# A change to a kernel

A Trainium2 kernel in raw Bass. Each change is traced through the code before it is run; then its result is given, and at the end why.

## The inputs

From the reference program:

~~~python
D_MODEL = 1024
BATCH = 1
SEQ = 512
DEPTH = 2
CHUNK = 64
LEFT_CHUNKS = 8
BAND_CHUNKS = LEFT_CHUNKS + 1
N_HEADS = 16
HEAD_DIM = D_MODEL // N_HEADS
REL_CLIP = 128
LRU_WIDTH = ((4 * D_MODEL // 3 + 127) // 128) * 128
N_LRU_BLOCKS = 16
LRU_BLOCK = LRU_WIDTH // N_LRU_BLOCKS
LRU_C = 8.0
CONV_WIDTH = 4
D_FF = 4 * D_MODEL
N_A_LAYERS = DEPTH // 2
N_B_LAYERS = DEPTH - N_A_LAYERS
EPS = 1e-6
PLE_DIM = 256
HEAD_DIM_2 = 64
DA_HEADS = 4
DA_V = 2 * HEAD_DIM_2
DA_QK = DA_HEADS * 2 * HEAD_DIM_2
DA_WIDTH = DA_HEADS * DA_V
MLA_HEADS = 8
MLA_NOPE = 64
MLA_ROPE = 32
MLA_V = 64
MLA_Q_RANK = 256
MLA_KV_RANK = 128
MLA_WIDTH = MLA_HEADS * MLA_V
SW_HEADS = 8
SW_KV_HEADS = 2
SW_GROUP = SW_HEADS // SW_KV_HEADS
SW_WINDOW = 128
SW_WIDTH = SW_HEADS * HEAD_DIM_2
N_BRANCHES = 3
REL_BUCKETS = 32
REL_MAX_DIST = 128
BIAS_HEADS = DA_HEADS + SW_HEADS
Q_BLOCK = 128
ROPE_THETA = 10000.0
NEG = -1e30
IN_TOTAL = sum(IN_SIZES)
_drawn_inputs = setup_inputs
def setup_inputs(seed=0):
    out = dict(first_inputs(seed))
    for name, value in second_inputs(seed + 1).items():
        if name != "x":
            out[name + "_2"] = value
    return out
def setup_inputs(seed=0):
    import zlib
    import numpy as np
    out = dict(_drawn_inputs(seed))
    spreads = {}
    factors = {'lru_gate_a_b': 8.0,
     'lru_gate_x_b': 8.0,
     'kv_norm_g': 5.972,
     'kv_ada_b': 7.373,
     'k_norm_g': 8.0,
     'q_norm_g': 8.0,
     'rel_bias': 3.472,
     'rel_bias_2': 2.78,
     'da_lambda_2': 4.979,
     'da_subln_2': 18.399,
     'mla_q_norm_2': 8.0,
     'mla_kv_norm_2': 3.44,
     'sw_sinks_2': 35.405,
     'norm_post_2': 3.658}
    for name, (base, spread) in spreads.items():
        noise = np.random.default_rng([zlib.crc32(name.encode()), seed]).standard_normal(out[name].shape)
        drawn = base * np.exp(spread * noise) if base else spread * noise
        out[name] = __import__('jax').numpy.asarray(drawn.astype(out[name].dtype))
    for name, factor in factors.items():
        out[name] = (out[name] * factor).astype(out[name].dtype)
    return out
~~~

## The kernel

This version passes the check below. Parts that the changes do not touch are left out, as marked.

~~~python
from contextlib import ExitStack, contextmanager
import math
import numpy as np
import concourse.bass as bass
from concourse import mybir
F32 = mybir.dt.float32
F32R = mybir.dt.float32r
I32 = mybir.dt.int32
ALU = mybir.AluOpType
ACT = mybir.ActivationFunctionType
AX = mybir.AxisListType.X
P = 128
T = 512
D = 1024
KD = D // P
NT = T // P
W = 1408
KW = W // P
# ... lines 19 to 23 left out
HD = 64
# ... lines 25 to 54 left out
class Lane:
    def __init__(self, name, eng, sem, plan):
        self.name, self.e, self.sem, self.plan = name, eng, sem, plan
# ... lines 58 to 68 left out
    def done(self, ins, ev):
        ins.then_inc(self.sem, 1)
        if self.in_loop is None:
            self.total += 1
        else:
            self.local += 1
        self.plan["events"][ev] = (self.name, self.total + self.local, self.in_loop)
def build(nc, io, plan, counted):
    ctx = ExitStack()
    with ctx:
        def sb(name, shape, dt=F32):
            return ctx.enter_context(nc.sbuf_tensor(name, shape, dt))
        def sem(name):
            return ctx.enter_context(nc.semaphore(name))
        h = sb("h", [P, KD, T])
        xh, xl = sb("xh", [P, KD, T], F32R), sb("xl", [P, KD, T], F32R)
        bh, bl = sb("bh", [P, KW, T], F32R), sb("bl", [P, KW, T], F32R)
        bC, bD, bT = sb("bC", [P, KW, T]), sb("bD", [P, KW, T]), sb("bT", [P, KW, T])
# ... lines 87 to 98 left out
        ps = [ctx.enter_context(nc.psum_tensor(f"ps{b}", [P, T], F32)) for b in range(8)]
# ... lines 100 to 102 left out
        s_raw = [sem(f"s_raw{p}") for p in range(2)]
        s_hi, s_lo = sem("s_hi"), sem("s_lo")
        s_unit = sem("s_unit")
        s_bank = [sem(f"s_bank{b}") for b in range(8)]
        s_par = sem("s_par")
        s_cst = sem("s_cst")
        s_crow = sem("s_crow")
        s_x = [sem(f"s_x{k}") for k in range(4)]
        s_a0 = [sem(f"s_a0{k}") for k in range(ADA_FIRST)]
        s_ada = [sem(f"s_ada{k}") for k in range(5)]
        s_aux = sem("s_aux")
        s_bias = sem("s_bias")
        s_out = sem("s_out")
        s_apart = sem("s_apart")
        s_ready = sem("s_ready")
        s_score = sem("s_score")
        s_sread = sem("s_sread")
        s_nm = sem("s_nm")
        s_exp = sem("s_exp")
        s_w = sem("s_w")
        s_t = sem("s_t")
# ... lines 124 to 129 stand in the diff
            return vec[:, VEC[name] + k:VEC[name] + k + n]
        def vdyn(name, k, n=1):
            return vec[:, bass.ds(VEC[name] + k, n)]
        def program(L):
# ... lines 134 to 140 left out
            def need(ev, it=None):
                who, value, in_loop = counted["events"].get(ev, ("dve", 1, None))
                if in_loop is not None:
                    value = value + (L.i if it is None else it) * counted["per_iteration"][in_loop]
                e.wait_ge(sems[who], value)
# ... lines 146 to 149 left out
            def split(u0, it, q):
                p, k = place(u0, it, q)
                if act:
                    e.wait_ge(s_raw[p], 16 * (k + 1))
                    e.wait_ge(s_unit, 2 * k + p - 1)
                    e.activation(wh[p][:], raw[p][:], ACT.Copy).then_inc(s_hi, 1)
# ... lines 156 to 198 left out
            def apart():
                e.sem_inc(s_apart, 1)
# ... lines 201 to 204 left out
            def ada_bias(a, n, src=None):
                if isinstance(a, int):
                    dst, bias = mod[:, a:a + n], v("ada_b", a, n)
                else:
                    dst, bias = mod[:, bass.ds(a, n)], vdyn("ada_b", a, n)
# ... lines 210 to 293 left out
            def square(s, k, src, sq, wait):
                if act:
                    wait()
# ... lines 297 to 302 left out
            def idle_passes(k, bank=5):
                def run():
                    if pe:
                        for _ in range(k):
                            e.matmul(ps[bank][:], bh[:, 0, 0:P], bh[:, 1, :], start=True, stop=True)
# ... lines 308 to 317 left out
            def rstd_of(s, n, width, sq, between=(lambda: None, lambda: None), late=lambda: None):
                root, part = sm[:, 0:NT], sm[:, NT:2 * NT]
# ... lines 320 to 325 left out
                    done(e.tensor_copy(part, ps[6][:, 0:NT]), s + "copy")
# ... lines 327 to 407 left out
            def split_second(u):
                p, k = place(u, 0, 0)
                if act:
                    e.wait_ge(s_unit, u - 1)
                    e.activation(wh[p][:, 4:8, :], raw[p][:, 4:8, :], ACT.Copy).then_inc(s_hi, 1)
                if dve:
                    e.wait_ge(s_hi, u + 1)
                    e.tensor_tensor(wl[p][:, 4:8, :], raw[p][:, 4:8, :], wh[p][:, 4:8, :].bitcast(F32), ALU.subtract).then_inc(s_lo, 1)
# ... lines 416 to 468 left out
            if pe:
                for s_ in (*s_bank, s_score):
                    e.sem_inc(s_, 1)
                for s_ in (s_sread, s_exp, s_t, s_pt, s_pv, s_o):
                    e.sem_inc(s_, 2)
# ... lines 474 to 549 left out
            if act:
                for q in range(2):
                    e.wait_ge(s_raw[q], 16)
                    e.activation(wh[q][:], raw[q][:], ACT.Copy).then_inc(s_hi, 1)
            if dve:
# ... lines 555 to 557 left out
                for q in range(2):
                    e.wait_ge(s_hi, q + 1)
                    e.tensor_tensor(wl[q][:], raw[q][:], wh[q][:].bitcast(F32), ALU.subtract).then_inc(s_lo, 1)
# ... lines 561 to 631 left out
            def gelu_of(j, n):
# ... lines 633 to 654 left out
                if dve:
                    need(f"A{j}th")
                    e.scalar_tensor_tensor(bC[:, j, :], x2, 1.0, ps[bk][:], ALU.add, ALU.mult).then_inc(s_bank[bk], 1)
# ... lines 658 to 841 left out
            def mlp(s, g2, ada0, nxt, between, early=None):
# ... lines 843 to 846 left out
                for c in range(N_FF):
                    for n in range(2 * KD):
                        up, i, q = n < KD, 2 * KD * c + n, n % 2
                        bk, used = i % 4, b[i % 4] + i // 4
                        ev = f"{s}{c}"
# ... lines 852 to 919 left out
            def norm_mod(s, n, src_cols, gain, region, fresh=None):
                sh, sc = src_cols
# ... lines 922 to 929 left out
            def copy_out(bank, used, dst):
                if act:
                    e.activation(dst, ps[bank][:], ACT.Copy).then_inc(s_bank[bank], 1)
# ... lines 933 to 941 left out
            def by_block(ap):
                return ap.rearrange("p (i f) -> p i f", i=NT)
# ... lines 944 to 967 left out
                            done(e.scalar_tensor_tensor(x, ps[2 + m][:, 0:st["nk"]], st["scale"][m], st["bias"][m], ALU.mult, ALU.add), f"{s}{n}st{m}")
# ... lines 969 to 1118 left out
            N = KD * NT
# ... lines 1120 to 1130 left out
            def value_turn(j):
                b = j % 2
                turn_tile(f"V{j}", b, BK[b], lambda i: raw_v[:, P * i:P * i + P], lambda: None)
                if dve:
                    need(f"V{j}tt")
                    e.tensor_copy(v_tok(j), by_block(ps[b][:])).then_inc(s_bank[b], 1)
# ... lines 1137 to 1149 left out
            for n in range(N):
                j, i = n // NT, n % NT
                nk = P * (i + 1)
                steps.append(dict(
                    q=[bT[HD * m:HD * m + HD, j, P * i:P * i + P] for m in range(2)],
                    k=[bC[HD * m:HD * m + HD, j, 0:nk] for m in range(2)], nk=nk,
                    ready=(lambda j=j: first_step(j)) if i == 0 else (lambda: None),
# ... lines 1157 to 1304 left out
            C_RQ, C_RK, C_SSQ, C_NEG, C_SUB, C_ES, C_CF, C_JUNK = 704, 708, 712, 728, 744, 746, 754, 756
            col = lambda c, n=1: crow[:, c:c + n]
            diagonal = crow[:, 576:704]
            NARROW, WIDE = [0, 1], [2, 3, 4, 5, 0, 1]
            ring, pool_of_banks = [0], [NARROW]
            def banks(which):
                ring[0], pool_of_banks[0] = 0, which
# ... lines 1312 to 1329 left out
            class Unit:
                def __init__(self, kind, name, dst=None, wait=None, k=0, gates=None, first=False, last=False, ready=None):
                    self.kind, self.name, self.dst, self.wait = kind, name, dst, wait
                    self.k, self.gates, self.first, self.last, self.ready = k, gates, first, last, ready
                    self.u, self.at = 0, []
            last_add = [None]
            def unit_half(it, part):
# ... lines 1337 to 1342 left out
                if pe:
# ... lines 1344 to 1347 left out
                    if it.kind == "sum":
                        e.wait_ge(s_bank[bank], used + 1)
                        for kt in range(4):
                            o = it.dst + kt
                            if part == 0 and it.ready:
                                need(f"{it.ready}hi{kt}")
                                need(f"{it.ready}lo{kt}")
                            mm = mm3(ps[bank][:], p, 4 * part + kt, bh[:, o, :], bl[:, o, :], kt == 0, kt == 3)
                        if part == 0:
                            done(mm, it.name + "half")
                    else:
                        if part == 0:
                            e.wait_ge(s_bank[bank], used + 1)
                        for kt in range(KD // 2 * part, KD // 2 * (part + 1)):
                            if it.ready:
                                need(f"{it.ready}hi{kt}")
                                need(f"{it.ready}lo{kt}")
                            mm = mm3(ps[bank][:], p, kt, xh[:, kt, :], xl[:, kt, :], kt == 0, kt == KD - 1)
                    if part:
                        mm.then_inc(s_unit, 1)
# ... lines 1368 to 1373 stand in the diff
                if dve:
                    if m == 0:
                        need(it.name + "half")
                    else:
                        unit_read(it.u, 0, 0)
                    out_of(g)
                    if last_add[0]:
                        need(last_add[0])
                    e.scalar_tensor_tensor(y if it.first else bT[:, 10, :], g.dst, 1.0, ps[bank][:], ALU.add, ALU.mult)\
# ... lines 1383 to 1387 left out
            def unit_out(it, sums_first=0, low_later=False):
                for m in range(sums_first) if it.kind == "sum" else ():
                    sum_out(it, m)
                bank, used = it.at[0]
                src = ps[bank][:]
                if act:
                    unit_read(it.u, 0, 0)
                    if it.wait:
                        it.wait()
                if it.kind == "copy" and act:
# ... lines 1398 to 1403 stand in the diff
                    if dve:
                        need(it.name + "th")
                        e.scalar_tensor_tensor(it.dst, bD[:, 10, :], 1.0, src, ALU.add, ALU.mult).then_inc(s_bank[bank], 1)
                if it.kind == "low":
                    if act:
                        done(e.activation(bC[:, 7 + it.k, :], src, ACT.Square), it.name + "sq")
                        done(e.activation(bh[:, 8 + it.k, :], src, ACT.Copy, scale=it.dst), it.name + "hi")
                    if dve:
                        need(it.name + "hi")
                        e.scalar_tensor_tensor(bl[:, 8 + it.k, :], src, it.dst, bh[:, 8 + it.k, :].bitcast(F32),
# ... lines 1414 to 1419 stand in the diff
                    y, at = bT[:, it.k + m, :], Y_AT[it.k + m]
                    if act:
                        need(f"{it.name}y{m}")
                        done(e.activation(bh[:, at, :], y, ACT.Copy, scale=0.5), f"{it.last}hi{it.k + m}")
                    if dve:
                        need(f"{it.last}hi{it.k + m}")
                        done(e.scalar_tensor_tensor(bl[:, at, :], y, 0.5, bh[:, at, :].bitcast(F32), ALU.mult, ALU.subtract),
                             f"{it.last}lo{it.k + m}")
            def fill(halves, k, state):
                out = []
                for it, part in halves[state[0]:state[0] + k]:
                    unit_half(it, part)
                    if part:
                        out.append(it)
                state[0] += k
                return out
            def halves_of(items):
                return [(it, part) for it in items for part in range(2)]
            def whole_unit(it):
                for part in range(2):
                    unit_half(it, part)
                unit_out(it, 2 if it.last else 1)
            Y_AT = [4, 5, 6, 7, 8, 9, 10, 0]
            def da_pair(s, q, k, bias, v_rows, sc, pt, o_rows):
                nm, rs, ri = (lambda n, m, c=c: sm[:, c + 2 * (n % 4) + m:c + 2 * (n % 4) + m + 1] for c in (SNG, SSM, SIN))
                nk = lambda n: P * (n % NT + 1)
                def scores(n):
                    if pe:
                        i = n % NT
# ... lines 1449 to 1457 stand in the diff
                            need(f"{s}{n}sc{m}")
                            if n >= 2:
                                need(f"{s}{n - 2}w" if m else f"{s}{n - 2}t")
                            x = sc(n, m)[:, 0:nk(n)]
                            done(e.scalar_tensor_tensor(x, ps[2 + m][:, 0:nk(n)], HD ** -0.5, bias(n // NT)[:, T - nk(n):T],
# ... lines 1463 to 1465 left out
                def exponentials(n):
                    if act:
                        for m in range(2):
                            need(f"{s}{n}mx{m}")
                            x = sc(n, m)[:, 0:nk(n)]
                            done(e.activation(x, x, ACT.Exp, bias=nm(n, m), accum_out=rs(n, m)), f"{s}{n}ex{m}")
                def combine(n):
                    if dve:
                        c, cf = 2 * (n % 4), col(C_CF + n % 2)
                        need(f"{s}{n}ex1")
                        done(e.reciprocal(sm[:, SIN + c:SIN + c + 2], sm[:, SSM + c:SSM + c + 2]), f"{s}{n}ri")
                        need(f"{s}{n}ri")
                        if n >= 2:
                            need(f"{s}{n - 2}w")
                        done(e.scalar_tensor_tensor(cf, ri(n, 1), sm[:, SLN + 2:SLN + 3], rs(n, 0), ALU.mult, ALU.mult), f"{s}{n}cf")
                        need(f"{s}{n}cf")
                        x = sc(n, 0)[:, 0:nk(n)]
                        done(e.scalar_tensor_tensor(x, sc(n, 1)[:, 0:nk(n)], cf, x, ALU.mult, ALU.add), f"{s}{n}w")
# ... lines 1484 to 1516 left out
                return scores, maximum, exponentials, combine, turn, turned, values, results
            def low_pair(s, steps, sc, pt):
# ... lines 1519 to 1525 left out
                def row(n, m):
                    nk = steps[n]["nk"]
                    return sc(n, 0)[:, nk * m:nk * m + nk] if whole(n) else sc(n, m)[:, 0:nk]
                def scores(n):
                    st = steps[n]
                    if pe:
                        st["ready"]()
                        for m in range(2):
# ... lines 1534 to 1545 stand in the diff
                        return
                    for m in range(2):
                        need(f"{s}{n}sc{m}")
                        x = ps[2 + m][:, 0:nk]
                        if st["low"]:
# ... lines 1551 to 1553 left out
                        else:
# ... lines 1555 to 1557 left out
                            done(e.scalar_tensor_tensor(row(n, m), x, HD ** -0.5, st["bias"][m], ALU.mult, ALU.add), f"{s}{n}st{m}")
                    if st["low"]:
                        need(f"{s}{n}rm1")
                        done(e.tensor_scalar(nm(n, 0, 2), nm(n, 0, 2), st["scale"], None, ALU.mult), f"{s}{n}mx")
                    else:
                        need(f"{s}{n}st1")
                        x = sc(n, 0)[:, 0:2 * nk].rearrange("p (m k) -> p m k", m=2)
# ... lines 1565 to 1658 left out
            def gates_and_sums(name, base, tiles, ready, first=False, last=False):
                g, sums = [], []
                for m in range(KD):
                    earlier = [x for x in g if x.dst is tiles[m]]
                    by = sums[g.index(earlier[-1]) // 2] if earlier else None
                    wait = (lambda by=by, c=g.index(earlier[-1]) % 2: out_of(by, c)) if by else None
                    g.append(Unit("gate", f"{name}g{m}", tiles[m], wait))
# ... lines 1666 to 1672 left out
            for l in range(2):
# ... lines 1674 to 1724 left out
                if dve:
                    dl = crow[:, 256 * l:256 * l + 256].rearrange("p (a d) -> p a d", a=4)
                    need(f"{n}nlo{KD - 1}")
                    for m in range(2):
                        done(e.tensor_tensor(bD[:, 10, HD * m:HD * m + HD], dl[:, 2 * m, :], dl[:, 2 * m + 1, :], ALU.mult), n + "l0")
                    need(n + "l0")
                    for m in range(2):
                        done(e.tensor_reduce(sm[:, SLN + m:SLN + m + 1], bD[:, 10, HD * m:HD * m + HD], AX, ALU.add), n + "l1")
# ... lines 1733 to 1735 left out
                if dve:
                    need(n + "l2")
                    done(e.tensor_tensor(sm[:, SLN + 2:SLN + 3], sm[:, SLN + 1:SLN + 2], sm[:, SLN:SLN + 1], ALU.subtract), n + "l3")
                    need(n + "l3")
                    done(e.tensor_scalar(sm[:, SLN + 2:SLN + 3], sm[:, SLN + 2:SLN + 3], lam_init, None, ALU.subtract), n + "l4")
# ... lines 1741 to 1743 left out
                if act:
                    need(f"{n}nlo{KD - 1}")
                    e.dma_start(bT[:, 4:8, :], io["da_bias"]).then_inc(s_bias, 16)
# ... lines 1747 to 1771 stand in the diff
                def low_sums(s):
                    bank, used = grab()
                    sums_at.extend((bank, used))
                    if pe:
                        out_of(low[2])
                        e.wait_ge(s_bank[bank], used + 1)
                        for t in range(NT):
                            r = slice(P * t, P * t + P)
                            for k in range(2):
                                e.matmul(ps[bank][:, t:t + 1], bC[:, 7 + k, r], ones[:, 0:1], start=k == 0, stop=k == 1)
                            mm = e.matmul(ps[bank][:, NT + t:NT + t + 1], bC[:, 9, r], ones[:, 0:1], start=True, stop=True)
# ... lines 1783 to 1790 left out
                        e.wait_ge(s_bank[bank], used + 2)
                        done(e.reciprocal(col(C_RQ, 2 * NT), col(C_RQ, 2 * NT)), s + "inv")
                        need(s + "inv")
                        done(e.tensor_scalar(col(C_RQ, NT), col(C_RQ, NT), MLA_QK ** -0.5, None, ALU.mult), s + "rqs")
# ... lines 1795 to 1813 stand in the diff
                        turn(k)
                    for it in outs:
                        unit_out(it, low_later=it is rope_key)
                    if 0 <= k < N:
                        turned(k)
                    if 0 <= k - 1 < N:
# ... lines 1820 to 1822 left out
                    if k == N - 1:
                        low_roots(n + "B", sums_at)
                s = n + "B"
                banks(WIDE)
                if act:
                    need(n + f"D{N - 1}ssq")
                    done(e.activation(col(C_SSQ, 16), col(C_SSQ, 16), ACT.Sqrt, scale=1.0 / P, bias=v("eps")), s + "ssq")
                kr, raw_rope, tmp = bA[:, 3, :], (lambda r: bD[:, 4 + r, :]), bT[:, 10, :]
                qn, kn, qr, vt = ((lambda t, b=b, at=at: b[:, at + t, :]) for b, at in ((bC, 0), (bD, 0), (bC, 8), (bC, 4)))
                if pe:
                    out_of(rope_key)
# ... lines 1834 to 1854 left out
                for t in range(4):
# ... lines 1856 to 1858 left out
                    if act:
# ... lines 1860 to 1863 left out
                        e.activation(qn(t), ps[bank][:], ACT.Copy).then_inc(s_bank[bank], 1)
# ... lines 1865 to 1873 left out
                if act:
                    need(s + "spread")
                    e.activation(bA[:, 2, :], ps[bank][:], ACT.Copy).then_inc(s_bank[bank], 1)
                if dve:
                    e.wait_ge(s_bank[bank], used + 2)
                for r in range(2):
# ... lines 1880 to 1882 left out
                    if act:
                        need(f"{s}qr{r}")
                        e.activation(raw_rope(r), ps[bank][:], ACT.Copy).then_inc(s_bank[bank], 1)
# ... lines 1886 to 1906 left out
                for t in range(NT):
# ... lines 1908 to 1922 left out
                    if act:
# ... lines 1924 to 1929 left out
                        e.activation(vt(t), ps[bank][:], ACT.Copy, scale=col(C_RK + t)).then_inc(s_bank[bank], 1)
# ... lines 1931 to 1934 left out
                low_used = list(BK)
                banks(NARROW)
                gA, sA = gates_and_sums(n + "E", 0, [bT[:, 8, :], bT[:, 9, :]] * 4, n + "A", first=True)
                whole_unit(gA[0])
# ... lines 1939 to 1952 stand in the diff
                    for bank in WIDE:
                        e.wait_ge(s_bank[bank], low_used[bank] + 1)
                steps = []
                for k in range(N):
                    t, i = k // NT, k % NT
                    if k < NM:
                        r = [slice(HD * m, HD * m + HD) for m in range(2)]
                        rr = [slice(HD * m + 32 * (t % 2), HD * m + 32 * (t % 2) + 32) for m in range(2)]
                        nk = P * (i + 1)
                        steps.append(dict(
                            low=True, sink=None, nk=nk, scale=col(C_RQ + i), ready=low_ready if k == 0 else nothing, values=nothing,
                            q=[qn(t)[r[m], P * i:P * i + P] for m in range(2)], k=[kn(t)[r[m], 0:nk] for m in range(2)],
                            qr=[qr(t // 2)[rr[m], P * i:P * i + P] for m in range(2)], kr=[kr[rr[m], 0:nk] for m in range(2)],
                            v=[[vt(b)[:, HD * (2 * t + m):HD * (2 * t + m) + HD] for b in range(i + 1)] for m in range(2)]))
                    else:
                        t -= 4
                        k0 = P * max(i - 1, 0)
                        nk = P * (i + 1) - k0
                        r = [slice(HD * m, HD * m + HD) for m in range(2)]
                        sink = [crow[:, C_NEG + 8 * l + t:C_NEG + 8 * l + t + 5:4],
# ... lines 1973 to 1981 stand in the diff
                    s, steps, lambda k, m: bD[:, 4 + 2 * (k % 2) + m, :], lambda k, m: turned_rows[2 * (k % 2) + m])
                gB, sB = gates_and_sums(n + "F", 4, [bT[:, 8, :], bT[:, 9, :]] * 4, n + "Mb")
                gB[0].wait, gB[1].wait = (lambda: out_of(sA[3], 0)), (lambda: out_of(sA[3], 1))
                th = [bC[:, 4 + m, :] for m in range(4)] + [bT[:, 8, :], bT[:, 9, :]]
                gC, sC = gates_and_sums(n + "H", 0, th + th[:2], n + "Mc", last=n + "Y")
# ... lines 1987 to 1999 stand in the diff
                def bias_load(t):
                    e.dma_start(sw_bias(t), io["sw_bias"][t]).then_inc(s_bias, 16)
                for k in range(-1, N + 2):
                    if 0 <= k < N:
                        scaled(k)
                    if k + 1 < N:
# ... lines 2006 to 2009 left out
                    outs = fill(halves, 2, state)
                    if act and k in (9, 16, 20, 24):
                        t = (9, 16, 20, 24).index(k)
                        need(f"{s}{(7, 15, 19, 23)[t]}" + ("sc1" if t < 2 else "st1"))
                        bias_load(t)
                    if k + 1 < N:
                        exponentials(k + 1)
                    if 0 <= k < N:
                        turn(k)
                    for it in outs:
                        unit_out(it, 2)
                        if it is units["v"]:
# ... lines 2022 to 2028 left out
                            if dve:
                                need(n + "vtt")
                                e.tensor_copy(sw_v, by_block(ps[value_at[0]][:])).then_inc(s_bank[value_at[0]], 1)
# ... lines 2032 to 2045 left out
                if act:
                    e.dma_start(bD[:, 0:2, :], io["ple"][l]).then_inc(s_aux, 16)
                u0, b = U[0], list(BK)
                zsq = lambda k: bD[:, 2 + k, :]
                for m in range(KD):
# ... lines 2051 to 2068 left out
                    if act:
                        e.activation(bC[:, m, :], ps[bk][:], ACT.Copy).then_inc(s_bank[bk], 1)
                    square(s + "z", m, bC[:, m, :], zsq(m), lambda: e.wait_ge(s_bank[bk], used + 2))
# ... lines 2072 to 2090 left out
                def side(i):
# ... lines 2092 to 2107 left out
                def side_out(i):
                    q, m = i // 4, i % 4
                    if act:
# ... lines 2111 to 2114 left out
                        e.activation(bT[:, i, :], ps[m][:], ACT.Copy).then_inc(s_bank[m], 1)
# ... lines 2116 to 2204 left out
            if sp:
# ... lines 2206 to 2209 left out
                for p in range(2):
                    e.wait_ge(s_raw[p], 16 * (io["units"] // 2))
            assert U[0] + 2 == io["units"], U[0]
        for eng, name in ((block.sync, "sp"), (block.tensor, "pe"), (block.scalar, "act"),
                          (block.vector, "dve"), (block.gpsimd, "pool")):
            @eng
            def _(e, name=name):
                program(Lane(name, e, sems[name], plan))
# ... lines 2218 to 2220 left out
def _stream(a):
    units, blocks = [], []
    def block(w=None, r=0, cols=None):
        b = np.zeros((P, P), np.float32)
        if w is not None:
            part = w[r:r + P, cols]
# ... lines 2227 to 2231 left out
    def cols(n, width=P):
        return slice(n, n + width)
    def column(w, c, k0=0, n=KD):
        for k in range(n):
            block(w, P * (k0 + k), c)
# ... lines 2237 to 2255 left out
    def mlp(l):
        for c in range(N_FF):
            for n in range(KD):
                column(a["mlp_w1"][l], cols(D * c + P * n))
            for n in range(KD):
                column(a["mlp_w2"][l], cols(P * n), KD * c)
    mlp(0)
    for w, first in ((a["kv_w"], 0), (a["attn_w_q"][0], 0), (a["kv_w"], D), (a["attn_w_o"][0], 0)):
        for n in range(KD):
            column(w, cols(first + P * n))
    mlp(1)
    heads = [np.r_[HD * t:HD * (t + 1), HD * (t + 4):HD * (t + 5)] for t in range(4)]
    for l in range(2):
        w = a["w_in_2"][l]
        o = IN_OFF
        def summed(wb, m):
            for g in (m, m + 1):
                column(wb, cols(P * g), 0, 4)
        def head_cols(at, width, hs):
            return np.concatenate([np.arange(at + width * g, at + width * g + HD) for g in hs])
        wa, wb, wc = a["w_br_a_2"][l], a["w_br_b_2"][l], a["w_br_c_2"][l][np.concatenate(heads)]
        w_q, w_kv = a["mla_w_qb_2"][l], a["mla_w_kvb_2"][l]
        for k in range(KD):
# ... lines 2279 to 2285 stand in the diff
        for t in range(4):
            for k in range(2):
                block(w_q, P * k, head_cols(0, MLA_QK, (2 * t, 2 * t + 1)))
        for r in range(2):
            for k in range(2):
                block(w_q, P * k, np.concatenate([np.arange(MLA_QK * g + HD, MLA_QK * (g + 1)) for g in (4 * r, 4 * r + 2, 4 * r + 1, 4 * r + 3)]))
        for t in range(4):
            block(w_kv, 0, head_cols(0, P, (2 * t, 2 * t + 1)))
        for t in range(4):
            block(w_kv, 0, head_cols(HD, P, (2 * t, 2 * t + 1)))
        for _ in range(4):
            block()
        def gate(n, *ms):
            for m in ms:
                column(w, cols(o["g"] + D * n + P * m))
        sw_q = lambda t: column(w, o["cq"] + heads[t])
        sw_z = lambda t: column(w, o["cz"] + heads[t])
        lat_z = lambda t: column(w, cols(o["bz"] + P * t))
# ... lines 2304 to 2311 left out
        lat_z(2)
        column(w, cols(o["ck"]))
        gate(0, 6, 7)
        column(w, cols(o["cv"]))
# ... lines 2316 to 2323 stand in the diff
        sw_z(1)
        gate(1, 2)
        sw_q(3)
        gate(1, 3)
# ... lines 2328 to 2354 left out
def _vectors(a):
# ... lines 2356 to 2359 left out
    parts = dict(
# ... lines 2361 to 2368 left out
    return np.ascontiguousarray(np.concatenate([parts[k] for k in VEC], 1))
# ... lines 2370 to 2386 left out
def kernel(**inputs):
# ... lines 2388 to 2390 left out
    tiles = lambda x: np.ascontiguousarray(x.T.reshape(-1, P, T).transpose(1, 0, 2))
# ... lines 2392 to 2413 left out
    for _ in range(2):
# ... lines 2415 to 2419 left out
        plan = {"events": {}, "per_iteration": {}, "n": 0}
# ... lines 2421 to 2425 left out
~~~

## The check

Each version is built for the chip and then run in the instruction-level simulator with its race detector on. The run must end, and the outputs must be finite and agree with the reference within bounds. A version can fail by a data race, a semaphore race, a deadlock, NaN or inf, wrong values, a read of memory that it has not written, or a refusal by the build. The simulator fills memory that was never written with NaN and refuses most reads of bytes that still belong to an earlier tile.

## Change 1, to the kernel above

~~~diff
--- before.py
+++ after.py
@@ -124,6 +124,8 @@
         s_pt = sem("s_pt")
         s_pv = sem("s_pv")
         s_o = sem("s_o")
+        s_query = [sem(f"s_query{p}") for p in range(2)]
+        s_key = [sem(f"s_key{p}") for p in range(2)]
         sems = {n: sem(f"lane_{n}") for n in ("pe", "act", "dve", "pool", "sp")}
         block = ctx.enter_context(nc.Block())
         def v(name, k=0, n=1):
@@ -1368,6 +1370,18 @@
             def out_of(it, m=0):
                 bank, used = it.at[m]
                 e.wait_ge(s_bank[bank], used + 2)
+            def head_unit(name, parts, side, k, wait=None, ready=None):
+                it = Unit("head", name, parts, wait, k=k, ready=ready)
+                it.side = side
+                return it
+            lower, upper = slice(0, HD), slice(HD, P)
+            PARTS = [0] * 4
+            def query_parts(tiles):
+                return [(x, m, tiles[m][(lower, upper)[x], :]) for m in range(2) for x in range(2)]
+            def key_parts(tiles):
+                return [(x, m, tiles[x][m][r, :]) for x in range(2) for m in range(2) for r in (lower, upper)]
+            def parts_ready(it):
+                e.wait_ge((s_query + s_key)[it.side], 16 * it.parts)
             def sum_out(it, m):
                 bank, used = it.at[m]
                 g, y = it.gates[m], bT[:, it.k + m, :]
@@ -1398,6 +1412,15 @@
                     e.activation(it.dst, src, ACT.Copy).then_inc(s_bank[bank], 1)
                 if it.kind == "gate" and act:
                     e.activation(it.dst, src, ACT.Tanh, scale=0.5).then_inc(s_bank[bank], 1)
+                if it.kind == "head":
+                    hi, lo = bh[:, it.k, :], bl[:, it.k, :]
+                    if act:
+                        done(e.activation(hi, src, ACT.Copy), it.name + "hi")
+                    if dve:
+                        need(it.name + "hi")
+                        done(e.tensor_tensor(lo, src, hi.bitcast(F32), ALU.subtract), it.name + "lo")
+                        need(it.name + "lo")
+                        e.sem_inc(s_bank[bank], 1)
                 if it.kind == "silu":
                     if act:
                         done(e.activation(bD[:, 10, :], src, ACT.Tanh, scale=0.5), it.name + "th")
@@ -1414,6 +1437,18 @@
                                                ALU.mult, ALU.subtract).then_inc(s_bank[bank], 1)
                 if act or not low_later:
                     split(it.u + 2, 0, 0)
+                if it.kind == "head":
+                    PARTS[it.side] += len(it.dst)
+                    it.parts = PARTS[it.side]
+                    if pool:
+                        if it.wait:
+                            it.wait()
+                        for x, ev in enumerate(("hi", "lo")):
+                            need(it.name + ev)
+                            for part, m, to in it.dst:
+                                if part == x:
+                                    src = (bh, bl)[x][HD * m:HD * m + HD, it.k, :]
+                                    e.dma_start(to, src).then_inc((s_query + s_key)[it.side], 16)
                 for m in range(sums_first, 2) if it.kind == "sum" else ():
                     sum_out(it, m)
                 for m in range(2) if it.last else ():
@@ -1449,9 +1484,9 @@
                         for m in range(2):
                             if n:
                                 need(f"{s}{n - 1}st{m}")
-                            r = slice(HD * m, HD * m + HD)
-                            done(e.matmul(ps[2 + m][:, 0:nk(n)], q(n // NT)[r, P * i:P * i + P], k(n // NT)[r, 0:nk(n)],
-                                          start=True, stop=True), f"{s}{n}sc{m}")
+                            x, (kh, kl) = q(n // NT)[m][:, P * i:P * i + P], k(n // NT)
+                            e.matmul(ps[2 + m][:, 0:nk(n)], x, kh[m][:, 0:nk(n)], start=True, stop=False)
+                            done(e.matmul(ps[2 + m][:, 0:nk(n)], x, kl[m][:, 0:nk(n)], start=False, stop=True), f"{s}{n}sc{m}")
                 def maximum(n):
                     if dve:
                         for m in range(2):
@@ -1534,12 +1569,13 @@
                             if n:
                                 need(f"{s}{n - 1}" + (f"ex{m}" if steps[n - 1]["low"] else f"st{m}"))
                         out = [ps[2 + m][:, 0:st["nk"]] for m in range(2)]
-                        for m in range(2):
-                            mm = e.matmul(out[m], st["q"][m], st["k"][m], start=True, stop=not st["low"])
-                            if not st["low"]:
-                                done(mm, f"{s}{n}sc{m}")
+                        for m in range(2) if st["low"] else ():
+                            e.matmul(out[m], st["q"][m], st["k"][m], start=True, stop=False)
                         for m in range(2) if st["low"] else ():
                             done(e.matmul(out[m], st["qr"][m], st["kr"][m], start=False, stop=True), f"{s}{n}sc{m}")
+                        for m in range(2) if not st["low"] else ():
+                            e.matmul(out[m], st["q"][m], st["k"][m][0], start=True, stop=False)
+                            done(e.matmul(out[m], st["q"][m], st["k"][m][1], start=False, stop=True), f"{s}{n}sc{m}")
                 def maximum(n):
                     st, nk = steps[n], steps[n]["nk"]
                     if not dve:
@@ -1747,25 +1783,37 @@
                 for t in range(NT):
                     if act:
                         done(e.activation(bT[:, t, :], ps[2 + t][:], ACT.Copy, scale=sm[:, t:t + 1]), f"{n}v{t}")
-                dq, dk = (lambda t: bC[:, t % 2, :]), (lambda t: bC[:, 2 + t % 2, :])
+                def dq(t):
+                    return [bh[:, 4 * (t % 2) + m, :] for m in range(2)]
+                def dk(t):
+                    return [[x[:, 4 * (t % 2) + 2 + m, :] for m in range(2)] for x in (bh, bl)]
                 da_rows = lambda t: bD[:, 6 + t, :].rearrange("p (i f) -> p i f", i=NT)
                 s = n + "D"
                 scores, maximum, exponentials, combine, turn, turned, values, results = da_pair(
                     s, dq, dk, lambda t: bT[:, 4 + t, :], lambda t, b: bT[:, b, P * t:P * t + P],
                     lambda k, m: bD[:, 2 * (k % 2) + m, :], lambda k: bD[:, 4 + k % 2, :], da_rows)
                 N = 4 * NT
-                def scored(t):
-                    return (lambda: need(f"{s}{4 * t - 5}sc1")) if t > 1 else None
-                heads = [[Unit("copy", f"{n}aq{t}", dq(t), scored(t), ready=n + "n" if t == 0 else None), Unit("copy", f"{n}ak{t}", dk(t), scored(t))] for t in range(4)]
+                def key_free(t):
+                    def run():
+                        if t > 1:
+                            need(f"{s}{4 * t - 5}sc1")
+                        parts_ready(heads[t - 1][0])
+                    return run if t else None
+                def query_landed(t):
+                    return (lambda: parts_ready(heads[t - 1][1])) if t else None
+                heads = []
+                for t in range(4):
+                    heads.append([head_unit(f"{n}ak{t}", key_parts(dk(t)), 2 + t % 2, 9, key_free(t), n + "n" if t == 0 else None),
+                                  head_unit(f"{n}aq{t}", query_parts(dq(t)), t % 2, 10, query_landed(t))])
                 silu = [Unit("silu", f"{n}az{t}", bS[:, t, :]) for t in range(4)]
                 banks(NARROW)
-                for it in heads[0] + silu[:1]:
+                for it in heads[0] + silu[:1] + heads[1][:1]:
                     whole_unit(it)
                 low = [Unit("low", f"{n}bq{k}", v("mq_g", 2 * l + k), k=k) for k in range(2)]
                 low += [Unit("low", f"{n}bkv", v("mkv_g", l), k=2)]
                 rope_key = Unit("copy", f"{n}bkr", bC[:, 10, :])
-                halves, state = halves_of([it for t in range(1, 4) for it in heads[t] + silu[t:t + 1]] + low + [rope_key]), [0]
-                plan = [2, 2, 1, 1] * 3 + [2, 2, 2, 2] + [0, 0, 0]
+                halves, state = halves_of([it for t in range(1, 4) for it in heads[t][1:] + silu[t:t + 1] + [heads[t + 1][0] if t < 3 else low[0]]] + low[1:] + [rope_key]), [0]
+                plan = [1, 1, 2, 2] * 4 + [0, 0, 0]
                 if dve:
                     e.wait_ge(s_bias, 16 * NB[0])
                 sums_at = []
@@ -1795,19 +1843,18 @@
                 for k in range(-1, N + 2):
                     if 0 <= k - 2 < N:
                         results(k - 2)
-                    if 0 <= k < N:
-                        combine(k)
                     if dve and k == N - 1:
                         split(rope_key.u + 2, 0, 0)
                     if k + 1 < N:
                         if pe and (k + 1) % NT == 0:
                             for it in heads[(k + 1) // NT]:
-                                out_of(it)
+                                parts_ready(it)
                         scores(k + 1)
                         maximum(k + 1)
                     outs = fill(halves, plan[k + 1], state)
                     if k + 1 < N:
                         exponentials(k + 1)
+                        combine(k + 1)
                     if k == N - 1:
                         low_sums(n + "B")
                     if 0 <= k < N:
@@ -1939,14 +1986,20 @@
                 whole_unit(gA[1])
                 s = n + "M"
                 z_of = lambda t: (bA[:, 2, :], bC[:, 10, :])[t % 2]
-                sw_q = lambda t: bC[:, 2 + t % 2, :]
+                sw_q = lambda t: [x[:, (10, 3)[t % 2], :] for x in (bh, bl)]
                 sw_bias = lambda t: bC[:, 8 + t % 2, :]
-                sw_k, sw_raw, sw_v = bC[:, 0, :], bC[:, 1, :], by_block(bD[:, 2, :])
+                sw_k, sw_raw, sw_v = [[x[:, 8 + m, :] for m in range(2)] for x in (bh, bl)], bC[:, 1, :], by_block(bD[:, 2, :])
                 turned_rows = [bD[:, 8, :], bD[:, 9, :], bS[:, 0, :], bS[:, 1, :]]
                 NM = 4 * NT
                 N = 2 * NM
                 nothing = lambda: None
                 units = {}
+                def query_free(t):
+                    if t == 0:
+                        parts_ready(units["k"])
+                    if t > 1:
+                        need(f"{s}{4 * t + 11}sc1")
+                        parts_ready(units[f"q{t - 1}"])
                 def low_ready():
                     need(f"{n}Bkrro")
                     need(f"{n}Bq1ro")
@@ -1973,9 +2026,9 @@
                                 vec[:, VEC["sinks"] + 8 * l + t:VEC["sinks"] + 8 * l + t + 5:4]]
                         steps.append(dict(
                             low=False, sink=sink, nk=nk,
-                            ready=(lambda t=t: [out_of(units[x]) for x in ((f"q{t}", "k") if t == 0 else (f"q{t}",))]) if i == 0 else nothing,
+                            ready=(lambda t=t: [parts_ready(units[x]) for x in ((f"q{t}", "k") if t == 0 else (f"q{t}",))]) if i == 0 else nothing,
                             values=(lambda: e.wait_ge(s_bank[value_at[0]], value_at[1] + 2)) if k == NM else nothing,
-                            q=[sw_q(t)[r[m], P * i:P * i + P] for m in range(2)], k=[sw_k[r[m], k0:k0 + nk] for m in range(2)],
+                            q=[sw_q(t)[m][:, P * i:P * i + P] for m in range(2)], k=[[x[m][:, k0:k0 + nk] for x in sw_k] for m in range(2)],
                             bias=[sw_bias(t)[:, 2 * P * m + 2 * P - nk:2 * P * m + 2 * P] for m in range(2)],
                             v=[[sw_v[:, b, r[m]] for b in range(k0 // P, i + 1)] for m in range(2)]))
                 scores, maximum, exponentials, scaled, turn, turned, values = low_pair(
@@ -1987,13 +2040,13 @@
                 gC[4].wait, gC[5].wait = (lambda: out_of(sB[3], 0)), (lambda: out_of(sB[3], 1))
                 bz = [Unit("silu", f"{n}bz{t}", z_of(t)) for t in range(4)]
                 cz = [Unit("silu", f"{n}cz{t}", z_of(t)) for t in range(4)]
-                units["k"] = Unit("copy", f"{n}ck", sw_k, lambda: need(f"{s}3sc1"))
+                units["k"] = head_unit(f"{n}ck", key_parts(sw_k), 2, 10)
                 units["v"] = Unit("copy", f"{n}cv", sw_raw, lambda: need(f"{s}7sc1"))
                 for t in range(4):
-                    units[f"q{t}"] = Unit("copy", f"{n}cq{t}", sw_q(t), lambda t=t: need(f"{s}{(11, 15, 19, 23)[t]}sc1"))
+                    units[f"q{t}"] = head_unit(f"{n}cq{t}", query_parts(sw_q(t)), t % 2, 2 if t else 7, lambda t=t: query_free(t))
                 cq = [units[f"q{t}"] for t in range(4)]
                 items = [bz[0], sA[0], gA[2], gA[3], sA[1], bz[1], gA[4], gA[5], sA[2], bz[2], units["k"], gA[6], gA[7],
-                         units["v"], cq[0], bz[3], sA[3], cz[0], cq[1], gB[0], gB[1], cq[2], sB[0], cz[1], gB[2], cq[3],
+                         units["v"], cq[0], bz[3], sA[3], cq[1], cz[0], gB[0], gB[1], cq[2], sB[0], cz[1], gB[2], cq[3],
                          gB[3], cz[2], sB[1], gB[4], gB[5], cz[3], sB[2], gB[6]]
                 halves, state = halves_of(items), [0]
                 assert len(items) == N + 2
@@ -2279,7 +2332,7 @@
             for t in range(4):
                 block(w, P * k, cols(o["av"] + P * t))
         for t in range(4):
-            for name in ("aq", "ak", "az"):
+            for name in ("ak", "aq", "az"):
                 column(w, cols(o[name] + P * t))
         for c in (cols(o["bq"]), cols(o["bq"] + P), cols(o["bkv"]), np.tile(np.arange(o["bkr"], o["bkr"] + 32), 4)):
             column(w, c)
@@ -2316,8 +2369,8 @@
         sw_q(0)
         lat_z(3)
         summed(wa, 6)
+        sw_q(1)
         sw_z(0)
-        sw_q(1)
         gate(1, 0, 1)
         sw_q(2)
         summed(wb, 0)
~~~

### Trace

1. Hunks in order.
- Four DMA semaphores, `s_query[2]` and `s_key[2]`.
- Helpers `head_unit`, `query_parts`, `key_parts`, `parts_ready`, with counter `PARTS[4]`.
- `unit_out` for "head": ACT writes `bh[it.k]`, DVE writes `bl[it.k]`, then the bank increment.
- Pool DMAs from the staging slot to the operand tiles.
- Both score routines use 128-row operands (the second only in its steps that are not `low`) and two matmuls per bank.
- `dq`, `dk` move from `bC` to `bh`/`bl` 0..7; units become key then query, staged in slots 9 and 10; fill plan changes.
- `combine(k)` becomes `combine(k + 1)` after the exponentials; PE waits on `parts_ready`.
- M phase: `sw_q` in slots 10 and 3, `sw_k` in 8 and 9, staging 10, 7, 2; `query_free`; `cq[1]` and `cz[0]` swap.
- `_stream` reorders columns to suit.

2. Operand values. `query_parts` gives (x, m, half): tile m has hi of head m on rows 0..63 and lo on 64..127. `key_parts` puts hi of head m on both halves of `tiles[0][m]`, and lo on both halves of `tiles[1][m]`. Two matmuls give (hi+lo)·hi + (hi+lo)·lo, the full product. In M, `sw_q` is [bh slot, bl slot], indexed by m in both writer and reader; `k` is built as `[[x[m]...] for x in sw_k]`, so `[m][0]` is hi and `[m][1]` lo. Values agree.

3. Legality. Are float32r DMAs allowed? The Trainium skill's DMA page says a float32r destination always casts and that casts need GpSimd; these DMAs are under `if pool:`. All sit in SBUF. DVE's `tensor_tensor(lo, src, hi...)` has one PSUM input. Each score accumulation opens with start=True in its own bank `ps[2 + m]`, with width at most 512. Legal.

4. Bank release. Does ACT still read the bank when DVE increments? ACT's copy finishes as `hi`; DVE has `need(it.name + "hi")`, subtracts, has `need(it.name + "lo")`, then `sem_inc(s_bank[bank], 1)`. One increment per unit, as for "copy". Both reads precede it.

5. DA fill counts. Items after the whole units ak0, aq0, az0, ak1 are aq1, az1, ak2, aq2, az2, ak3, aq3, az3, low0, low1, low2, rope: 12 items, 24 halves. The plan sums to 6·4 = 24 and has 19 entries for k+1 = 0..18. Outs by k+1: aq1 1, az1 2, ak2 3, aq2 5, az2 6, ak3 7, aq3 9, az3 10, low0 11, low1 13, low2 14, rope 15. The stream order ak, aq, az per t matches. `low_sums` at k=15 finds low2 finished; the deferred DVE split of rope_key at k=15 also follows its unit.

6. Destination reuse in DA. ak2 (slots 2,3) at index 3: pool runs `key_free(2)`, needing `3sc1`; `scores(3)` is issued earlier at that index, so there is no cycle. aq2 (slots 0,1) comes later on pool, after that same wait. ak3 needs `7sc1` at index 7, and aq3 follows. PE waits `parts_ready` at indices 0, 4, 8, 12; the pairs were output by 0, 3, 5 and 9 at the latest. No early read.

7. Staging reuse. ak1's ACT write of slot 9 waits ak0's parts; aq1's write of slot 10 waits aq0's; the chain continues. But "low" units have no wait and low1 writes `bh[9]`, low2 `bh[10]`. Can they overwrite what ak3 or aq3 DMAs still read? PE at index 12 waits both parts before `scores(12)`; ACT's `exponentials(12)` depends on its maximum; low1's ACT write is at index 13 and low2's at 14. DVE's `bl` writes follow ACT's `hi`. Ordered through PE. low0 uses slot 8, no staging.

8. Semaphore counts. Several DMAs share one semaphore, and the skill warns that partial counts mix. Key units add 8 DMAs, query units 4. Side 2: ak0 waits for 128, ak2 for 256. Could ak2's increments satisfy the 128 wait? ACT and pool perform it in `key_free(1)`, PE at index 0, and ak2 is issued only after `3sc1` and ACT's `ak2hi`. Side 3's first wait (ak1) is in `key_free(2)` and PE index 4, before `7sc1`. Side 1 similarly: aq1 waited before aq3. Side 0: aq0 before aq2. Each wait is for the entire total issued so far.

9. `combine` move. `combine(0)` at k=-1 waits `ex1`, which ACT issues just before. The lambda result is older on DVE, and the later `need` of a head's `lo` on DVE covers it. For a middle trip, k=6, `combine(7)` reuses cf slot 1 after `5w`, and `turn(6)` uses `w6` from the trip before. Statistic slots n%4: `results(k - 2)` against `combine(k + 1)` is distance 3. The last, `combine(15)`, is at k=14, before `turn(15)`. The bodies of `results` and `turn` are left out; nothing printed breaks.

10. M phase timing: item j comes out at k=j-1. ck k=9, cq0 13, sA[3] 15, cq1 16, cq2 20, cq3 24. Step needs: scores(16) at k=15, 20 at 19, 24 at 23, 28 at 27. All outputs come first.
Slot 10 stages ck and then is cq0's destination: `query_free(0)` waits `parts_ready(units["k"])`. Slot 7 stages cq0; branch B's fourth row is expected there after step 15, whose values PE issues at k=16, after the step-16 `parts_ready`.

11. cq1 has no wait: `query_free(1)` does nothing. It stages in slot 2 and lands in `bh[3]`, `bl[3]`, which sA reads. Is sA[3] finished? The reordered list puts cq1 after sA[3] (index 17 against 16); PE matmuls complete in program order by the skill, and ACT's `hi` follows cq1's unit count. Pool waits `hi`. Closed. The stream swap of `sw_q(1)` and `sw_z(0)` matches.

12. cq2 needs `19sc1` and cq1's parts, cq3 `23sc1` and cq2's parts; destinations 10 and 3 were last read at steps 19 and 23. Branch C rows into slots 2 and 3 depend on values 27 and 31, after PE's `parts_ready(q3)` at step 28 and `scores(31)`. Their writing lines are left out. Slots 8 and 9 held MLA latents, read by PE in B before ck's unit; pool's DMAs follow ck's `hi`.

13. Layer 2: `PARTS` is made outside the layer loop, so counts continue with the semaphores. ak0's DMAs follow PE's new unit, after earlier `bh` reads on PE.

14. The riskiest new access is low1's write over ak3's staging slot 9, closed by PE's `parts_ready(it)` at index 12 ahead of `exponentials(12)`; next is cq1 into slot 3, closed by the item order, in which cq1 comes after sA[3]. No fault was found in printed lines, and a pass is the forecast; left-out writers of `bh` rows keep some doubt.

Verdict before the run: it passes the check (chance of passing: 80 in 100).

### Result

The version passed the check. It also gave the right result on a Trainium2 chip.

## Why change 1 passed

A near version failed with a semaphore race:

~~~text
SemaphoreRace: PE (I-6769) waits for semaphore $155 s_qk >= 128, which can be met by Pool (I-22995) (incremented it to 16), Pool (I-22996) (incremented it to 32), Pool (I-22997) (incremented it to 48), Pool (I-22998) (incremented it to 64), Pool (I-22999) (incremented it to 80), Pool (I-23000) (incremented it to 96), Pool (I-23001) (incremented it to 112), Pool (I-23002) (incremented it to 128) and also by Pool (I-22999) (incremented it to 80), Pool (I-23000) (incremented it to 96), Pool (I-23001) (incremented it to 112), Pool (I-23002) (incremented it to 128), Pool (I-23005) (incremented it to 144), Pool (I-23006) (incremented it to 160), Pool (I-23007) (incremented it to 176), Pool (I-2300 [cut]
~~~

From that version to this one (the hunks that bear on the fault; 7 others are left out):

~~~diff
--- before.py
+++ after.py
@@ -125,5 +125,6 @@
         s_pv = sem("s_pv")
         s_o = sem("s_o")
-        s_qk = sem("s_qk")
+        s_query = [sem(f"s_query{p}") for p in range(2)]
+        s_key = [sem(f"s_key{p}") for p in range(2)]
         sems = {n: sem(f"lane_{n}") for n in ("pe", "act", "dve", "pool", "sp")}
         block = ctx.enter_context(nc.Block())
@@ -1370,6 +1371,10 @@
                 bank, used = it.at[m]
                 e.wait_ge(s_bank[bank], used + 2)
+            def head_unit(name, parts, side, k, wait=None, ready=None):
+                it = Unit("head", name, parts, wait, k=k, ready=ready)
+                it.side = side
+                return it
             lower, upper = slice(0, HD), slice(HD, P)
-            PARTS = [0]
+            PARTS = [0] * 4
             def query_parts(tiles):
                 return [(x, m, tiles[m][(lower, upper)[x], :]) for m in range(2) for x in range(2)]
@@ -1377,5 +1382,5 @@
                 return [(x, m, tiles[x][m][r, :]) for x in range(2) for m in range(2) for r in (lower, upper)]
             def parts_ready(it):
-                e.wait_ge(s_qk, 16 * it.parts)
+                e.wait_ge((s_query + s_key)[it.side], 16 * it.parts)
             def sum_out(it, m):
                 bank, used = it.at[m]
@@ -1434,14 +1439,15 @@
                     split(it.u + 2, 0, 0)
                 if it.kind == "head":
-                    PARTS[0] += len(it.dst)
-                    it.parts = PARTS[0]
+                    PARTS[it.side] += len(it.dst)
+                    it.parts = PARTS[it.side]
                     if pool:
                         if it.wait:
                             it.wait()
-                        need(it.name + "hi")
-                        need(it.name + "lo")
-                        for x, m, to in it.dst:
-                            src = (bh, bl)[x][HD * m:HD * m + HD, it.k, :]
-                            e.dma_start(to, src).then_inc(s_qk, 16)
+                        for x, ev in enumerate(("hi", "lo")):
+                            need(it.name + ev)
+                            for part, m, to in it.dst:
+                                if part == x:
+                                    src = (bh, bl)[x][HD * m:HD * m + HD, it.k, :]
+                                    e.dma_start(to, src).then_inc((s_query + s_key)[it.side], 16)
                 for m in range(sums_first, 2) if it.kind == "sum" else ():
                     sum_out(it, m)
@@ -1787,22 +1794,24 @@
                     lambda k, m: bD[:, 2 * (k % 2) + m, :], lambda k: bD[:, 4 + k % 2, :], da_rows)
                 N = 4 * NT
-                def scored(t):
+                def key_free(t):
                     def run():
                         if t > 1:
                             need(f"{s}{4 * t - 5}sc1")
-                        parts_ready(heads[t - 1][1])
+                        parts_ready(heads[t - 1][0])
                     return run if t else None
+                def query_landed(t):
+                    return (lambda: parts_ready(heads[t - 1][1])) if t else None
                 heads = []
                 for t in range(4):
-                    heads.append([Unit("head", f"{n}ak{t}", key_parts(dk(t)), scored(t), k=9, ready=n + "n" if t == 0 else None),
-                                  Unit("head", f"{n}aq{t}", query_parts(dq(t)), k=10)])
+                    heads.append([head_unit(f"{n}ak{t}", key_parts(dk(t)), 2 + t % 2, 9, key_free(t), n + "n" if t == 0 else None),
+                                  head_unit(f"{n}aq{t}", query_parts(dq(t)), t % 2, 10, query_landed(t))])
                 silu = [Unit("silu", f"{n}az{t}", bS[:, t, :]) for t in range(4)]
+                banks(NARROW)
+                for it in heads[0] + silu[:1] + heads[1][:1]:
+                    whole_unit(it)
                 low = [Unit("low", f"{n}bq{k}", v("mq_g", 2 * l + k), k=k) for k in range(2)]
                 low += [Unit("low", f"{n}bkv", v("mkv_g", l), k=2)]
-                banks(NARROW)
-                for it in heads[0] + silu[:1] + low[:1]:
-                    whole_unit(it)
                 rope_key = Unit("copy", f"{n}bkr", bC[:, 10, :])
-                halves, state = halves_of([it for t in range(1, 4) for it in heads[t] + silu[t:t + 1]] + low[1:] + [rope_key]), [0]
+                halves, state = halves_of([it for t in range(1, 4) for it in heads[t][1:] + silu[t:t + 1] + [heads[t + 1][0] if t < 3 else low[0]]] + low[1:] + [rope_key]), [0]
                 plan = [1, 1, 2, 2] * 4 + [0, 0, 0]
                 if dve:
~~~

The weak place is PE's first `parts_ready(it)` in the score loop. `ak0` queues 8 Pool DMAs and `aq0` then queues 4 more without waiting for those 8 to land.

In the near version both used `s_qk`. The message says that PE's wait for 128 can be met by the eight increments up to 128, or by the last four of them together with increments labelled 144, 160 and onward. `ak0`'s eight parts bring `s_qk` to 128, so the increment to 144 is the first of `aq0`'s. PE could then pass with key parts missing.

The rule is in the message and in the Trainium skill's DMA page: DMAs finish independently, so those in flight on one semaphore can fill each other's count.

Here `then_inc((s_query + s_key)[it.side], 16)` and the matching `parts_ready` separate them. `ak0` is side 2, to 128; `aq0` is side 0, to 64; `ak1`, issued before the loop, is side 3. A side comes back only at t + 2. `key_free(2)` holds Pool on `need(f"{s}{4 * t - 5}sc1")`, that is `3sc1`, which PE reaches only after both first waits. `key_free(3)` needs `7sc1`, after PE's waits for pair 1. `aq2` and `aq3` follow on the same Pool queue.

The trace in hindsight. Step 8 decided it: it asked whether later DMAs could fill an earlier count, and closed that per side with `3sc1` and `7sc1`. In step 6, "by 0, 3, 5 and 9" is a loose bound: pair 1 is complete at index 1, as step 5 counts.

Step 9 leaves the bodies of `results` and `turn` open. Steps 10 and 12 place the branch rows and the timing of `values` from lines left out. The pass and the correct chip result show no fault from these in the runs made; the simulator's pass alone would not settle the chip.

To carry over. When a change sends several DMA groups through completion semaphores, check for each wait that every later DMA on that semaphore outside its counted total is ordered after the wait, or after the increments that the wait counts; alternating semaphores also need such a chain, from that wait or from those increments, to the next use of the same one.
